# A change to a kernel

A Trainium2 kernel in raw Bass. Each change is traced through the code before it is run; then its result is given, and at the end why.

## The inputs

From the reference program:

~~~python
D_MODEL = 1024
BATCH = 1
SEQ = 256
DEPTH = 1
ATT_HEADS = 8
ATT_KV_HEADS = 2
ATT_HEAD_DIM = 64
ATT_GROUP = ATT_HEADS // ATT_KV_HEADS
WINDOW = 128
ATT_BLOCK = 128
RET_HEADS = 4
RET_KEY_DIM = 128
RET_VAL_DIM = 256
RET_CHUNK = 128
D_FF = -(-8 * D_MODEL // (3 * 256)) * 256
EPS = 1e-6
ATT_Q_W = ATT_HEADS * ATT_HEAD_DIM
ATT_KV_W = ATT_KV_HEADS * ATT_HEAD_DIM
RET_QK_W = RET_HEADS * RET_KEY_DIM
RET_V_W = RET_HEADS * RET_VAL_DIM
IN_WIDTHS = (ATT_Q_W, ATT_KV_W, ATT_KV_W, RET_QK_W, RET_QK_W, RET_V_W, RET_V_W, D_MODEL, D_MODEL)
D_IN = sum(IN_WIDTHS)
CHUNK = 64
MIX_A_WIDTH = D_MODEL // 2
MIX_B_WIDTH = D_MODEL - MIX_A_WIDTH
A_GROUPS = 8
A_GROUP_DIM = MIX_A_WIDTH // A_GROUPS
A_BLOCK = 128
B_HEADS = 8
B_HEAD_DIM = MIX_B_WIDTH // B_HEADS
B_LEFT_CHUNKS = 8
B_BAND = (B_LEFT_CHUNKS + 1) * CHUNK
REL_CLIP = 128
PEER_HEADS = 8
PEER_NKEYS = 128
PEER_EXPERTS = PEER_NKEYS * PEER_NKEYS
PEER_QDIM = 256
PEER_HALF = PEER_QDIM // 2
PEER_TOPK = 16
def setup_inputs(seed=0):
    out = dict(first_inputs(seed))
    for name, value in second_inputs(seed + 1).items():
        if name != "x":
            out[name + "_2"] = value
    return out
def setup_inputs(seed=0):
    import zlib
    import numpy as np
    out = dict(_drawn_inputs(seed))
    spreads = {}
    factors = {'norm_mix': 3.041,
     'att_sinks': 9.862,
     'ret_gn_gain': 6.869,
     'norm_ffn': 3.694,
     'ln_mix_g_2': 3.991,
     'gmlp_norm_g_2': 20.04,
     'q_norm_g_2': 8.0,
     'k_norm_g_2': 8.0,
     'rel_bias_2': 22.477,
     'ln_ffn_g_2': 64.0,
     'gmlp_b_s_2': 3.485}
    for name, (base, spread) in spreads.items():
        noise = np.random.default_rng([zlib.crc32(name.encode()), seed]).standard_normal(out[name].shape)
        drawn = base * np.exp(spread * noise) if base else spread * noise
        out[name] = __import__('jax').numpy.asarray(drawn.astype(out[name].dtype))
    for name, factor in factors.items():
        out[name] = (out[name] * factor).astype(out[name].dtype)
    return out
~~~

## The kernel

This version passes the check below. Parts that the changes do not touch are left out, as marked.

~~~python
import math
from contextlib import ExitStack
import concourse.bass as bass
from concourse import mybir
def two_block_kernel(
    nc, x, x_t, w_in, att_sinks, w_att_o, w_ret_o, w_out, norm_ffn, w_gate, w_up, w_down,
    final_norm, seam_cols, w_in_2, gmlp_norm_g_2, gmlp_ws_t, rel_bias_2,
    w_out_2, ln_ffn_g_2, peer_w_query_2, peer_keys_t, peer_uv, out,
):
    f32, f32r, u32 = mybir.dt.float32, mybir.dt.float32r, mybir.dt.uint32
    ALU, ACT, AX = mybir.AluOpType, mybir.ActivationFunctionType, mybir.AxisListType
    ds = bass.ds
    P = 128
    S, D = x.shape[1], x.shape[2]
    TB = S // P
    KD = D // P
# ... lines 17 to 24 left out
    NKEYS, TOPK, PEER_HEADS = 128, 16, 8
    HP = 2 * PEER_HEADS
    REL = rel_bias_2.shape[2]
    CHUNK = 512
# ... lines 29 to 35 left out
    C_IN, C_ATT, C_RET, C_OUT, C_FF, C_DOWN, C_IN2, C_OUT2, C_QUERY, C_END = 0, 12, 14, 16, 18, 29, 40, 45, 47, 51
    N_FF = FF // 256
    assert N_FF == C_DOWN - C_FF == C_IN2 - C_DOWN
    def numbered(*groups):
        at, first = 0, {}
        for name, count in groups:
            first[name] = at
            at += count
        return first
# ... lines 45 to 55 stand in the diff
    RS = numbered(("norm1", 1), ("ret", 1), ("norm2", 2), ("final", 2), ("band", 1), ("gate", 1), ("norm4", 2))
    NORM = numbered(("norm2", 1), ("norm3", 1), ("norm4", 1))
    HEAD_Q = CHUNK // 2
    M_SECOND = C_OUT2 + 1
    RIGHT_FILLED, LEFT_FILLED = C_OUT2 + 1, C_OUT2 + 2
    FILLED_FIRST, FILLED_SECOND = C_OUT2 + 3, C_OUT2 + 4
    FREED_OUT2 = [(C_OUT2 + 1) // 2 + 1, C_OUT2 // 2 + 1]
# ... lines 63 to 67 left out
    G_RET, G_BS, G_Q, G_K, G_MIX, G_COLS = 0, 8, 16, 17, 18, 32
    SC_MIX, SC_AQ, SC_FFN, SC_FINAL, SC_IN2, SC_PEER, SC_COLS = 0, 2, 4, 6, 8, 10, 12
# ... lines 70 to 75 left out
    with ctx:
        def sb(name, shape, dt=f32):
            return ctx.enter_context(nc.sbuf_tensor(name, shape, dt))
        def sem(name):
            return ctx.enter_context(nc.semaphore(name))
        RAW, BIG, ARENA = 4 * 2048, TB * IN1 + 512, 12288
        AT_RAW = 0
        AT_BIG = AT_RAW + RAW
        AT_ARENA = AT_BIG + BIG
        AT_SPARE = AT_ARENA + ARENA
# ... lines 86 to 89 left out
        ctx.enter_context(nc.sbuf_tensor("slab", [P, SLAB], f32))
        def at(name, offset, shape, dt=f32):
            return nc.alloc_sbuf_tensor_at(name, shape, dt, offset=slab_at + 4 * offset)
        x_sb = sb("x_sb", [P, TB, D])
        hT = [sb("hT_hi", [P, KD, S], f32r), sb("hT_lo", [P, KD, S], f32r)]
        gains_xT = sb("gains_xT", [P, G_COLS + TB * D])
        gains = gains_xT[:, 0:G_COLS]
        xn = gains_xT[:, G_COLS:G_COLS + TB * D].rearrange("p (b d) -> p b d", b=TB)
        w_both = at("w_both", AT_W, [P, 2, 4, 1024], f32r)
        w_split = [w_both[:, i] for i in range(2)]
        last_raw = at("last_raw", AT_W, [P, 2, 4, 1024])
        raw = at("raw", AT_RAW, [P, 2, 2, 2048])
        query_hi_at = at("query_hi", AT_RAW + 4096, [P, 4, 2, CHUNK], f32r)
        late_raw = at("late_raw", AT_LATE, [P, 4, 2, CHUNK])
        uv_at = [AT_BIG + 2 * D * i for i in range(4)] + [AT_ARENA + 8192, AT_SPARE, AT_BIG + 10240, AT_ARENA + 2048]
        uv_ring = [at(f"uv_ring{i}", uv_at[i], [P, 2 * D]) for i in range(RING)]
        proj = at("proj", AT_BIG, [P, TB, IN1])
        proj2 = at("proj2", AT_BIG, [P, TB, IN2])
        ffn_row = at("ffn_row", AT_BIG + 2048, [P, D])
        rel_toep = at("rel_toep", AT_BIG + TB * IN2, [P, HEADS, 256])
        final_row = at("final_row", AT_BIG + 7168, [P, D])
        peer_row = at("peer_row", AT_BIG + 10240, [P, D])
        gate_row = at("gate_row", AT_BIG + 11264, [P, HALF])
        junk = at("junk", AT_ARENA, [P, 8, CHUNK])
        probs_of = [at("probs0", AT_ARENA, [P, HEADS, P])[:], at("probs1", AT_ARENA + 1024, [P, HEADS, 2 * P])[:]]
        probs_t = at("probs_t", AT_ARENA + 3072, [P, 24, P])
# ... lines 116 to 128 left out
        out2_split = [[at(f"out2_{name}{q}", place, [P, 1024], f32r) for q, place in enumerate(places)] for name, places in (
            ("hi", (AT_BIG + 7168, AT_SPARE, AT_BIG + 5120, AT_BIG + 6144)),
            ("lo", (AT_ARENA + 8192, AT_ARENA + 9216, AT_ARENA, AT_SPARE + 1024)))]
        first_split = [[at(f"first_{name}{q}", place, [P, 2, HEAD_Q], f32r) for q, place in enumerate(places)] for name, places in (
# ... lines 133 to 149 left out
        iota16 = sb("iota16", [P, TOPK])
# ... lines 151 to 164 left out
        T = AT_BIG + 8192
        tk_work = at("tk_work", T, [P, 2 * P])
        tk_rest = at("tk_rest", T + 256, [P, 2 * P])
        cand = at("cand", T + 512, [P, TOPK * TOPK])
        cand_rest = at("cand_rest", T + 768, [P, TOPK * TOPK])
        hit = at("hit", T + 1024, [P, TOPK, TOPK])
        expert = [at(f"expert{i}", T + 1280 + TOPK * i, [P, TOPK], u32) for i in range(2)]
        diag = [at(f"diag{i}", T + 1536 + 128 * i, [P, P]) for i in range(4)]
        tk_top = sb("tk_top", [P, 2, TOPK])
        tk_ix = sb("tk_ix", [P, 2, TOPK], u32)
        tk_ixf = sb("tk_ixf", [P, 2, TOPK])
# ... lines 176 to 178 left out
        pos_f = sb("pos_f", [P, 2, TOPK])
        picked = sb("picked", [P, 2, TOPK])
        eidx_f = sb("eidx_f", [P, TOPK])
# ... lines 182 to 189 left out
        gemm = [ctx.enter_context(nc.psum_tensor(f"gemm{i}", [P, CHUNK], f32)) for i in range(4)]
# ... lines 191 to 207 left out
        g_filled = [sem("g_filled0"), sem("g_filled1")]
        g_free = [sem(f"g_free{i}") for i in range(4)]
        tr_hi = sem("tr_hi")
        tr_filled = sem("tr_filled")
# ... lines 212 to 216 left out
        normed = sem("normed")
        squared = sem("squared")
        final_ready = sem("final_ready")
        max_ready, exp_done, probs_ready = sem("max_ready"), sem("exp_done"), sem("probs_ready")
        sink_ready = sem("sink_ready")
        ret_kd_ready, ret_qd_ready, ret_ready = sem("ret_kd_ready"), sem("ret_qd_ready"), sem("ret_ready")
# ... lines 223 to 228 stand in the diff
        keys_landed = sem("keys_landed")
        v_landed = [sem("v_landed0"), sem("v_landed1")]
        half_added = sem("half_added")
        soft_ready, gelu_done, wgt_done, diag_ready = sem("soft_ready"), sem("gelu_done"), sem("wgt_done"), sem("diag_ready")
# ... lines 233 to 235 left out
        class Steps:
            def __init__(self, engine, own):
                self.engine, self.own, self.n = engine, own, 0
            def put(self, ins):
                ins.then_inc(self.own, 1)
                self.n = self.n + 1
            def settle(self):
                self.engine.wait_ge(self.own, self.n)
            def link(self, ins):
                self.put(ins)
                self.settle()
# ... lines 247 to 274 left out
        SQUARES = numbered(("norm1", 4), ("norm2", 4), ("final", 8), ("gate", 2), ("norm4", 4))
# ... lines 276 to 278 left out
        def _(sp):
            def load_x(b):
                sp.dma_start(x_sb[:, b, :], x[0, b * P:(b + 1) * P, :]).then_inc(x_landed[b], 16)
            def load_xt(piece, k, n):
                cols = slice(G_COLS + k * S if k else 0, G_COLS + (k + n) * S)
                sp.dma_start(gains_xT[:, cols], x_t[:, cols]).then_inc(xt_landed[piece], 16)
# ... lines 285 to 351 left out
            for half in range(2):
                sp.wait_ge(lo_ready, 4 * C_OUT2 + 2 * half + 2)
# ... lines 354 to 358 left out
            for q in range(4):
                if q < 3:
                    sp.wait_ge(w_used, 3 * (M_SECOND - 1) + q + 1)
                else:
                    sp.wait_ge(g_filled[1], RIGHT_FILLED)
# ... lines 364 to 371 left out
        def _(pool):
# ... lines 373 to 379 left out
            nc.gpsimd.iota(iota16[:], pattern=[[1, TOPK]], base=0, channel_multiplier=0, allow_small_or_imprecise_dtypes=True).then_inc(consts_made, 1)
# ... lines 381 to 406 left out
            LAST = TB * PEER_HEADS - 1
            def gather(k, par, width=2 * D):
                nc.gpsimd.indirect_dma_start(
                    out=uv_ring[k % RING][:, 0:width], out_offset=None, in_=peer_uv,
                    in_offset=bass.IndirectOffsetOnAxis(ap=expert[par][:, k:k + 1], axis=0),
                ).then_inc(row_landed[k % RING], 16)
            pool.wait_ge(expert_ready, 1)
            for k in range(TOPK):
# ... lines 415 to 437 stand in the diff
            for k in range(APART, TOPK):
                nc.gpsimd.indirect_dma_start(
                    out=uv_ring[k % RING][:, D:2 * D], out_offset=None, in_=peer_uv,
                    element_offset=D, in_offset=bass.IndirectOffsetOnAxis(ap=expert[1][:, k:k + 1], axis=0),
                ).then_inc(v_landed[k - APART], 16)
        @block.scalar
        def _(act):
            nc.scalar.preload_act_table(ACT.Sqrt)
            def hi(prev, par, landed_at, n=1024, quarters=range(4)):
                for q in quarters:
# ... lines 448 to 451 left out
                    else:
                        act.wait_ge(g_filled[1], prev + 1)
# ... lines 454 to 456 left out
            def squares(b, half, spill=None):
                cols = slice(half * CHUNK, (half + 1) * CHUNK)
                nc.scalar.activation(junk[:, 4 + 2 * b + half if spill is None else spill, :], x_sb[:, b, cols], ACT.Square, scale=D ** -0.5,
                                     accum_out=ss[:, 2 * b + half:2 * b + half + 1]).then_inc(squared, 1)
# ... lines 461 to 464 left out
            def residual_in(c, b):
                act.wait_ge(g_free[2 * (c % 2) + b], c // 2 + 1)
            def root_of(name, b):
                act.wait_ge(var_ready, RS[name] + b + 1)
                nc.scalar.activation(sd[:, b:b + 1], var[:, b:b + 1], ACT.Sqrt).then_inc(sd_ready, 1)
# ... lines 470 to 472 left out
            def tile_out(c, par, b, dst, func=ACT.Copy, scale=1.0, width=CHUNK):
                act.wait_ge(g_filled[b], c + 1)
                nc.scalar.activation(dst, gemm[2 * par + b][:, 0:width], func, scale=scale).then_inc(g_free[2 * par + b], 1)
            def pairs_out(c, par, dst, scale):
                for b in range(TB):
                    act.wait_ge(g_filled[b], c + 1)
# ... lines 479 to 484 left out
            def softmax_exp(first, b, heads=range(HEADS)):
                act.wait_ge(max_ready, first + b + 1)
# ... lines 487 to 489 left out
            def tr_out_copy(n, dst, rows=P, scale=1.0, tiles=4):
                act.wait_ge(tr_filled, n + 1)
                nc.scalar.activation(dst, trb[n % 2][0:rows, :].rearrange("p (k t) -> p k t", k=tiles), ACT.Copy, scale=scale).then_inc(tr_out[n % 2], 1)
# ... lines 493 to 508 left out
            def values_hi(b):
                m = MM[f"o_band_{b}"]
                act.wait_ge(g_filled[b], C_IN2 + 5)
                act.wait_ge(mm_filled, m + 1)
                nc.scalar.activation(hT[0][:, 4:8, b * P:(b + 1) * P], mmb[m % 2][:].rearrange("p (k t) -> p k t", k=4), ACT.Copy).then_inc(tr_hi, 1)
            def one_hi_columns(name, half, b):
                t = TR[name]
                act.wait_ge(tr_filled, t + 1)
                nc.scalar.activation(hT[0][:, 4 * half:4 * half + 4, b * P:(b + 1) * P], trb[t % 2][:].rearrange("p (k t) -> p k t", k=4),
                                     ACT.Copy).then_inc(tr_hi, 1)
# ... lines 519 to 529 left out
            for q in range(4):
                if q < 3:
                    act.wait_ge(xt_landed[q], 16)
                for k in (2 * q, 2 * q + 1):
                    nc.scalar.activation(hT[0][:, k, :], xT[:, k, :], ACT.Copy, scale=gains[:, G_MIX + k:G_MIX + k + 1]).then_inc(xt_hi, 1)
# ... lines 535 to 701 left out
            for b in range(TB):
                act.wait_ge(g_free[b], (C_IN2 + 2) // 2 + 1)
                nc.scalar.activation(xn[:, b, 0:HALF], proj2[:, b, HALF:D], ACT.Square, accum_out=ss[:, b:b + 1]).then_inc(squared, 1)
# ... lines 705 to 717 left out
            def out2_hi(quarters):
                for q in quarters:
                    act.wait_ge(w_landed[1][q // 2], landed(C_OUT2))
                    nc.scalar.activation(out2_split[0][q][:], raw[:, 1, q // 2, (q % 2) * 1024:(q % 2 + 1) * 1024], ACT.Copy).then_inc(out2_hi_ready, 1)
            def out2_main_hi(q):
                hi(C_OUT2 - 1, 0, landed(C_OUT2 + 1), quarters=(q,))
            def first_hi(quarters):
                for q in quarters:
                    act.wait_ge(w_landed[1][q // 2], landed(C_QUERY))
                    nc.scalar.activation(first_split[0][q][:], query_raw(0, q, FIRST_COLS), ACT.Copy).then_inc(first_hi_ready, 1)
            def query_hi(n, quarters):
                for q in quarters:
# ... lines 730 to 737 left out
                    else:
                        act.wait_ge(g_filled[1], FILLED_SECOND + n - 1 if n else RIGHT_FILLED)
# ... lines 740 to 772 left out
            def first_query():
                scaled("norm4", 1)
                act.wait_ge(g_filled[0], FILLED_FIRST)
                nc.scalar.activation(neg_dist[:], gemm[2][:, 0:HEAD_Q], ACT.Copy, scale=query_scale(0)).then_inc(g_free[2], 1)
# ... lines 777 to 784 left out
                nc.scalar.activation(tk_work[:], mmb[m % 2][:, 0:2 * P], ACT.Copy).then_inc(mm_out[m % 2], 1)
            def second_out():
                act.wait_ge(g_filled[0], FILLED_SECOND)
                nc.scalar.activation(qp[:, 0, HEAD_Q:CHUNK], gemm[2][:, HEAD_Q:CHUNK], ACT.Copy, scale=query_scale(0)).then_inc(g_free[2], 1)
# ... lines 789 to 796 left out
            def queries_out(n, b):
                scaled("norm4", b + 1)
                act.wait_ge(g_filled[b], FILLED_SECOND + n)
                nc.scalar.activation(qp[:, b, :], gemm[2 + b][:], ACT.Copy, scale=query_scale(b)).then_inc(g_free[2 + b], 1)
# ... lines 801 to 807 left out
                at = b * PEER_HEADS + 2 * n
                mm_out_copy(query_score(n, b), peer_sc[:, at:at + 2, :].rearrange("p n k -> p (n k)"))
            def best_exp(n, par):
                act.wait_ge(best_ready, n + 1)
# ... lines 812 to 830 stand in the diff
                    if k == TOPK - 2 and exp_next:
                        best_exp(n + 1, 1 - par)
                    act.wait_ge(row_dotted, n * TOPK + (k + 1))
                    nc.scalar.activation(hid_g[par][:, k:k + 1], hid[par][:, k:k + 1], ACT.Gelu_apprx_tanh,
# ... lines 835 to 866 left out
        def _(dve):
# ... lines 868 to 877 left out
            def lo_columns(name, jobs=range(4), gain=None):
                for n in jobs:
# ... lines 880 to 882 left out
                    if gain is None:
                        V.tensor_tensor(hT[1][:, 4 * half:4 * half + 4, b * P:(b + 1) * P], trb[t % 2][:].rearrange("p (k t) -> p k t", k=4),
                                        hT[0][:, 4 * half:4 * half + 4, b * P:(b + 1) * P].bitcast(f32), ALU.subtract).then_inc(tr_out[t % 2], 1)
                    else:
                        for k in range(4):
                            g = gain + 4 * half + k
                            ins = V.scalar_tensor_tensor(out=hT[1][:, 4 * half + k, b * P:(b + 1) * P], in0=trb[t % 2][:, k * P:(k + 1) * P],
# ... lines 890 to 892 left out
            def one_lo_columns(name, half, b):
                t = TR[name]
                dve.wait_ge(tr_hi, SPLIT[name] + 1)
                cols = slice(b * P, (b + 1) * P)
                V.tensor_tensor(hT[1][:, 4 * half:4 * half + 4, cols], trb[t % 2][:].rearrange("p (k t) -> p k t", k=4),
                                hT[0][:, 4 * half:4 * half + 4, cols].bitcast(f32), ALU.subtract).then_inc(tr_out[t % 2], 1)
# ... lines 899 to 901 left out
            def inverse_root(at, width, job, dst=None, done=None):
# ... lines 903 to 911 left out
                ins = V.tensor_tensor(r if dst is None else dst, r, t, ALU.mult)
# ... lines 913 to 919 left out
            def variance(name, b):
                dve.wait_ge(squared, SQUARES[name] + (4 if b else 2 if name == "norm4" else 3))
                V.tensor_scalar(var[:, b:b + 1], ss[:, 2 * b:2 * b + 1], ss[:, 2 * b + 1:2 * b + 2], EPS, ALU.add, ALU.add).then_inc(var_ready, 1)
            def gained(b, half, row):
                cols = slice(half * CHUNK, (half + 1) * CHUNK)
                V.tensor_tensor(xn[:, b, cols], x_sb[:, b, cols], row[:, cols], ALU.mult).then_inc(normed, 1)
            for q in range(4):
                for k in (2 * q, 2 * q + 1):
                    dve.wait_ge(xt_hi, k + 1)
                    V.scalar_tensor_tensor(out=hT[1][:, k, :], in0=xT[:, k, :], scalar=gains[:, G_MIX + k:G_MIX + k + 1],
                                           in1=hT[0][:, k, :].bitcast(f32), op0=ALU.mult, op1=ALU.subtract).then_inc(xt_split, 1)
                for k in (2 * q, 2 * q + 1):
                    dve.wait_ge(first_k_hi, k + 1)
                    ins = V.tensor_tensor(first_part_of(w_split[1], k), first_raw(k), first_part_of(w_split[0], k).bitcast(f32), ALU.subtract)
                    ins.then_inc(lo_ready if k % 2 else first_k_lo, 1)
            lo_at(1, n=512)
            dve.wait_ge(squared, SQUARES["norm1"] + 4)
# ... lines 937 to 962 left out
            def alibi_scores(jobs):
                for n in jobs:
# ... lines 965 to 967 left out
                    for h in range(hn):
                        ins = V.scalar_tensor_tensor(out=probs_of[b][:, h0 + h, :], in0=neg_dist[:, 2 * P - w:2 * P], scalar=slopes[h0 + h],
# ... lines 970 to 986 left out
            for b in range(TB):
                ins = V.tensor_tensor(sink_e[:, b, :], sinks[:], mx[:, b, :], ALU.subtract)
# ... lines 989 to 1010 left out
            for h in range(RH):
# ... lines 1012 to 1015 left out
                for c in range(TB):
                    ins = V.scalar_tensor_tensor(out=ret_s[:, h, c, :], in0=mmb[m % 2][:, c * P:(c + 1) * P], scalar=RET_SCALE,
# ... lines 1018 to 1043 left out
            V.tensor_scalar(var[:, 0:TB * RH], mv[:, :, 1], EPS, None, ALU.add).then_inc(var_ready, 1)
# ... lines 1045 to 1065 left out
            for n in range(2):
                if n == 1:
                    lo_at(14)
                for b in range(TB):
                    dve.wait_ge(g_filled[b], C_ATT + n + 1)
                    dve.wait_ge(g_free[2 * n + b], 5)
                    ga = proj[:, b, GA + n * CHUNK:GA + (n + 1) * CHUNK]
                    V.tensor_tensor(ga, gemm[2 * n + b][:], ga, ALU.mult).then_inc(g_free[2 * n + b], 1)
            for n in range(2):
                lo_at(15 + n)
                for b in range(TB):
                    dve.wait_ge(g_filled[b], C_RET + n + 1)
                    gr = proj[:, b, GR + n * CHUNK:GR + (n + 1) * CHUNK]
                    V.tensor_tensor(gr, gemm[2 * n + b][:], gr, ALU.mult).then_inc(g_free[2 * n + b], 1)
                for b in range(TB):
                    dve.wait_ge(g_free[2 * n + b], (C_RET + n) // 2 + 1)
# ... lines 1082 to 1091 stand in the diff
                    else:
                        ins = V.scalar_tensor_tensor(out=xs, in0=xs, scalar=scales[:, scale + b:scale + b + 1], in1=gemm[2 * p + b][:], op0=ALU.mult, op1=ALU.add)
                    ins.then_inc(g_free[2 * p + b], 1)
            def norm_behind(name, c, row, at, scale=None):
                dve.wait_ge(g_free[2 * (1 - c % 2)], (c - 1) // 2 + 1)
                gained(0, 0, row)
                residual(c, 1, (0,), scale)
# ... lines 1099 to 1156 left out
            def down_in(b, halves=range(2)):
                dve.wait_ge(g_filled[b], C_IN2)
                for n in halves:
                    xs = x_sb[:, b, n * CHUNK:(n + 1) * CHUNK]
                    V.tensor_tensor(xs, gemm[2 * n + b][:], xs, ALU.add).then_inc(g_free[2 * n + b], len([c for c in range(C_DOWN, C_IN2) if c % 2 == n]))
            def times_gain(b):
                dve.wait_ge(tr_filled, TR["norm3"] + 2 * b + 2)
                dve.wait_ge(squared, SQUARES["final"] + 2 * (b + 1))
                for n in range(2):
                    cols = slice(n * CHUNK, (n + 1) * CHUNK)
                    V.tensor_tensor(x_sb[:, b, cols], x_sb[:, b, cols], final_row[:, cols], ALU.mult).then_inc(final_ready, 1)
# ... lines 1168 to 1176 left out
            dve.wait_ge(squared, SQUARES["final"] + 4)
# ... lines 1178 to 1180 left out
            first, v, s2 = scales[:, SC_FINAL:SC_FINAL + TB], var[:, 2:2 + TB], newton[:, 4:4 + TB]
            inverse_root(0, TB, RS["final"], dst=first)
            in2_lo(1, quarters=(2,))
            dve.wait_ge(squared, SQUARES["final"] + 8)
# ... lines 1185 to 1187 left out
            V.tensor_scalar(v, s2, EPS, None, ALU.add).then_inc(var_ready, 1)
            in2_lo(1, quarters=(3,))
            inverse_root(2, TB, RS["final"] + 1, dst=s2)
            V.tensor_tensor(scales[:, SC_IN2:SC_IN2 + TB], s2, first, ALU.mult).then_inc(scale_ready, 1)
# ... lines 1192 to 1198 left out
            V.tensor_scalar(var[:, 0:32], ss[:, 0:32], 1.0 / HD, EPS, ALU.mult, ALU.add).then_inc(var_ready, 1)
            inverse_root(0, 32, RS["band"])
            for b in range(TB):
                qk = proj2[:, b, D:2 * D].rearrange("p (n h d) -> p n h d", n=2, d=HD)
                each = rstd[:, 0:32].rearrange("p (n b h) -> p n b h", n=2, b=TB)[:, :, b, :]
                V.tensor_tensor(qk, qk, each.unsqueeze(3).to_broadcast([P, 2, HEADS, HD]), ALU.mult).then_inc(qk_normed, 1)
# ... lines 1205 to 1231 left out
            dve.wait_ge(squared, SQUARES["gate"] + 2)
            V.tensor_scalar(var[:, 0:TB], ss[:, 0:TB], 1.0 / HALF, EPS, ALU.mult, ALU.add).then_inc(var_ready, 1)
# ... lines 1234 to 1239 left out
            def band_probs(b, part=0, parts=1):
# ... lines 1241 to 1246 left out
                V.tensor_tensor(heads(probs_of[b]), heads(probs_of[b]), heads(sums.to_broadcast([P, HEADS, (b + 1) * P])), ALU.mult).then_inc(probs_ready, 1)
            def values_lo(b):
                m = MM[f"o_band_{b}"]
                dve.wait_ge(tr_hi, SPLIT[f"values_{b}"] + 1)
                cols = slice(b * P, (b + 1) * P)
                V.tensor_tensor(hT[1][:, 4:8, cols], mmb[m % 2][:].rearrange("p (k t) -> p k t", k=4), hT[0][:, 4:8, cols].bitcast(f32),
                                ALU.subtract).then_inc(mm_out[m % 2], 1)
            def gate_out(n):
                m = MM["gate"] + n
                dve.wait_ge(mm_filled, MM["gate"] + 2)
                for b in range(TB):
                    ins = V.tensor_tensor(proj2[:, b, HALF + 4 * n * HD:HALF + 4 * (n + 1) * HD].rearrange("p (g c) -> p g c", g=4),
# ... lines 1259 to 1264 left out
            def gated(b):
# ... lines 1266 to 1268 left out
                V.tensor_tensor(proj2[:, b, 0:HALF], proj2[:, b, 0:HALF], proj2[:, b, HALF:D], ALU.mult).then_inc(gated_ready, 1)
            def out2_lo(quarters):
                for q in quarters:
                    dve.wait_ge(out2_hi_ready, q + 1)
                    V.tensor_tensor(out2_split[1][q][:], raw[:, 1, q // 2, (q % 2) * 1024:(q % 2 + 1) * 1024],
                                    out2_split[0][q][:].bitcast(f32), ALU.subtract).then_inc(out2_lo_ready, 1)
            def out2_main_lo(q):
                lo(C_OUT2 - 1, 0, quarters=(q,))
            def first_lo(quarters):
                for q in quarters:
                    dve.wait_ge(first_hi_ready, q + 1)
                    V.tensor_tensor(first_split[1][q][:], query_raw(0, q, FIRST_COLS), first_split[0][q][:].bitcast(f32),
# ... lines 1281 to 1289 stand in the diff
                inverse_root(b, 1, RS["norm4"] + b, dst=scales[:, SC_PEER + b:SC_PEER + b + 1], done=scale_ready)
            def query_lo(n, q):
                dve.wait_ge(hi_ready, 4 * (M_SECOND + n - 1) + q + 1)
                if n == 1 and q < 3:
                    dve.wait_ge(w_used, 3 * M_SECOND + q + 1)
                elif n == 1:
                    dve.wait_ge(g_filled[1], FILLED_SECOND)
# ... lines 1297 to 1335 left out
            def selection(n, par, scores=()):
                halves = [slice(a * P, (a + 1) * P) for a in range(2)]
# ... lines 1338 to 1342 left out
                def first_tops():
                    for bank, count in scores:
                        dve.wait_ge(mm_out[bank], count)
# ... lines 1346 to 1376 left out
                def experts():
# ... lines 1378 to 1383 left out
                    for a in range(2):
                        me.put(V.tensor_tensor(hits[a], hits[a], tk_ixf[:, a, :].unsqueeze(1).to_broadcast([P, TOPK, TOPK]), ALU.mult))
                    me.settle()
                    for a in range(2):
                        me.put(V.tensor_reduce(picked[:, a, :], hits[a], axis=AX.X, op=ALU.add))
                    me.settle()
                    me.link(V.scalar_tensor_tensor(out=eidx_f[:], in0=picked[:, 0, :], scalar=float(NKEYS), in1=picked[:, 1, :], op0=ALU.mult, op1=ALU.add))
                    V.tensor_copy(expert[par][:], eidx_f[:]).then_inc(expert_ready, 1)
# ... lines 1392 to 1405 stand in the diff
                values = tk_rest if eight else tk_work
                halves = [slice(a * P, (a + 1) * P) for a in range(2)]
                cols = slice(8 * eight, 8 * eight + 8)
                me.settle()
                dve.sem_inc(dve_held, 1)
                for a in range(2):
                    me.put(V.max(tk_top[:, a, cols], values[:, halves[a]]))
                me.settle()
# ... lines 1414 to 1421 stand in the diff
                return V.tensor_tensor(out.rearrange("p (i j) -> p i j", i=n), tk_top[:, 0, 0:n].unsqueeze(2).to_broadcast([P, n, n]),
                                       tk_top[:, 1, 0:n].unsqueeze(1).to_broadcast([P, n, n]), ALU.add)
            def first_eight():
                me.settle()
                me.put(V.tensor_copy(tk_ixf[:, :, 0:EIGHT], tk_ix[:, :, 0:EIGHT]))
                me.put(sums(corner, EIGHT))
# ... lines 1428 to 1440 stand in the diff
                me.link(sums(cand[:], TOPK))
                me.put(V.tensor_copy(cand[:].rearrange("p (i j) -> p i j", i=TOPK)[:, 0:EIGHT, 0:EIGHT], corner_rest.rearrange("p (i j) -> p i j", i=EIGHT)))
            def second_eight():
                me.settle()
                dve.sem_inc(dve_held, 1)
                me.put(V.max(best[0][:, EIGHT:TOPK], cand[:]))
# ... lines 1447 to 1450 left out
            def dots(n, par, b, rows):
                for k in rows:
                    dve.wait_ge(row_landed[k % RING], n * 32 + 16 * (k // RING + 1))
                    u_row = uv_ring[k % RING][:, 0:D]
                    V.tensor_tensor_reduce(out=u_row, in0=u_row, in1=xn[:, b, :], scale=1.0, scalar=0.0, op0=ALU.mult,
                                           op1=ALU.add, accum_out=hid[par][:, k:k + 1]).then_inc(row_dotted, 1)
# ... lines 1457 to 1471 left out
            def first_tile_out():
                dve.wait_ge(row_free, RING + ROWS)
                for n in range(2):
                    cols = slice(n * CHUNK, (n + 1) * CHUNK)
                    ins = V.tensor_tensor(xn[:, 0, cols], gemm[n][:], x_sb[:, 0, cols], ALU.add)
# ... lines 1477 to 1479 left out
            def last_tile_out():
# ... lines 1481 to 1487 left out
                me.link(V.tensor_tensor(right, gemm[3][:], right, ALU.add))
                V.scalar_tensor_tensor(out=xn[:, 1, CHUNK:D], **weighed(APART + 1)).then_inc(out_ready, 1)
                dve.wait_ge(half_added, 1)
                V.tensor_tensor(xn[:, 1, 0:CHUNK], gemm[2][:], x_sb[:, 1, 0:CHUNK], ALU.add).then_inc(out_ready, 1)
            def scored(m):
                return [(m % 2, m // 2 + 1)]
            for bank, count in scored(MM["first_s"]):
# ... lines 1495 to 1510 stand in the diff
                steps = me.n
                expert_head(n, n % 2, 0, scores=late_scores.get(n, ()), first_at=2 if n == 1 else 0, after=remainders.get(n, {}), then={} if n else {0: lambda: peer_scale(1)})
            PER = me.n - steps
            with dve.Fori(0, 3) as i:
# ... lines 1515 to 1523 left out
        def _(pe):
# ... lines 1525 to 1536 left out
            def turn(n, sources, rows=P):
                bank = tr_bank(n)
# ... lines 1539 to 1541 left out
            def three(bank, act_k, w, b, first, last):
                cols = slice(b * P, (b + 1) * P)
                nc.tensor.matmul(bank, act_k[0][:, cols], w[0], start=first, stop=False)
                nc.tensor.matmul(bank, act_k[0][:, cols], w[1], start=False, stop=False)
                return nc.tensor.matmul(bank, act_k[1][:, cols], w[0], start=False, stop=last)
            def done(q, b, ins):
                if q == 3:
                    ins.then_inc(g_filled[b], 1)
# ... lines 1550 to 1579 left out
            def norm_columns(name, b):
                def rows(n, half, b):
                    pe.wait_ge(normed, 4 * NORM[name] + n + 1)
# ... lines 1583 to 1646 left out
            def mix_values(p_name, o_name, values, tiles=range(TB)):
                for b in tiles:
                    for n in ((0, 1), (2, 3, 4, 5))[b]:
                        tr_ready(TR[p_name] + n)
                    bank = mm_bank(MM[o_name] + b)
# ... lines 1652 to 1657 left out
            def ret_scores(heads):
                for h in heads:
                    tr_ready(TR["ret_qk"] + h)
                    bank = mm_bank(MM["ret_s"] + h)
# ... lines 1662 to 1667 left out
            def ret_state():
# ... lines 1669 to 1671 left out
                for n in range(2):
                    bank = mm_bank(MM["ret_state"] + n)
# ... lines 1674 to 1678 left out
            def ret_out(heads):
# ... lines 1680 to 1683 left out
                for h in heads:
                    pe.wait_ge(ret_qd_ready, h + 1)
                    mm_ready(MM["ret_s"] + h)
                    bank = mm_bank(MM["ret_o"] + h)
# ... lines 1688 to 1749 left out
            for b in range(TB):
                for f, q in [(f, q) for f in (9, 10) for q in range(4)] if b == 0 else [(f, q) for q in range(4) for f in (9, 10)]:
# ... lines 1752 to 1756 left out
                    cols = slice((f - 9) * CHUNK, (f - 8) * CHUNK)
                    last = three(gemm[2 * n + b][:], [a[:, 2 * f + k, :] for a in ffT], [w[:, q, cols] for w in w_split], b, False, f == 10 and k == 1)
                    if f == 10 and q == 3:
                        last.then_inc(g_filled[b], 2)
# ... lines 1761 to 1783 left out
            def band_values(b, pairs=range(PAIRS)):
# ... lines 1785 to 1789 left out
                bank = mm_bank(MM[f"o_band_{b}"])
# ... lines 1791 to 1798 left out
            def gate():
                pe.wait_ge(gate_v_ready, TB)
                pe.wait_ge(ws_masked, 1)
                for n in range(2):
                    bank = mm_bank(MM["gate"] + n)
                    for g in range(4):
                        at = HALF + (4 * n + g) * HD
                        last = nc.tensor.matmul(bank[:, g * P:(g + 1) * P], ws_t[:, 4 * n + g, :], proj2[:, :, at:at + HD], start=True, stop=True)
# ... lines 1807 to 1809 left out
                turn(TR[f"mixed_0{b}"], [proj2[:, b, i * P:(i + 1) * P] for i in range(4)])
            def mixed_ready(q, b):
                if q == 0:
                    tr_ready(TR[f"mixed_0{b}"])
# ... lines 1814 to 1838 stand in the diff
                    pe.wait_ge(g_free[b], (C_IN2 + 4) // 2 + 1)
                mixed_ready(q, b)
# ... lines 1841 to 1853 stand in the diff
            def query_part(n, q, b):
                pe.wait_ge(lo_ready, 4 * (M_SECOND + n) + q + 1)
                if q == 0:
                    pe.wait_ge(g_free[2 + b], FREED_SECOND[b] + n - 1)
                done(q, b, steps(gemm[2 + b][:], lambda i, q, j: query_main(i, n, q)[:, j, :], q, b))
# ... lines 1859 to 1861 left out
            def score_query(n, b):
                tr_ready(TR["q_0_1"] if n == 0 else TR[f"q_{n}"] + b)
                bank = mm_bank(MM["s_0_1"] if n == 0 else MM[f"s_{n}"] + b)
# ... lines 1865 to 1882 left out
            tr_ready(TR["first_q"])
            pe.wait_ge(keys_landed, 16)
            bank = mm_bank(MM["first_s"])
            for i, turned_q in enumerate((age, q_pos)):
                last = nc.tensor.matmul(bank[:, i * P:(i + 1) * P], turned_q[:], keys_t[:, i, :], start=True, stop=True)
            last.then_inc(mm_filled, 1)
# ... lines 1889 to 1909 stand in the diff
                    last_head = end and b == TB - 1
                    if last_head and k >= APART:
                        pe.wait_ge(v_landed[k - APART], 16)
                    for n in range(1 if last_head and k >= APART else 2):
                        last_row = (APART - 1 if n else TOPK - 1) if last_head else TOPK - 1
                        last = nc.tensor.matmul(gemm[2 * b + n][:], diag[k % 4][:], uv_ring[k % RING][:, D + n * CHUNK:D + (n + 1) * CHUNK],
# ... lines 1916 to 1973 left out
~~~

## The check

Each version is built for the chip and then run in the instruction-level simulator with its race detector on. The run must end, and the outputs must be finite and agree with the reference within bounds. A version can fail by a data race, a semaphore race, a deadlock, NaN or inf, wrong values, a read of memory that it has not written, or a refusal by the build. The simulator fills memory that was never written with NaN and refuses most reads of bytes that still belong to an earlier tile.

## Change 1, to the kernel above

~~~diff
--- before.py
+++ after.py
@@ -45,11 +45,11 @@
     TR = numbered(("q_att", 2), ("k_att", 1), ("ret_qk", 4), ("p_att", 6),
                   ("ret", 4), ("merged", 4), ("norm2", 4), ("ff", 11), ("norm3", 4),
                   ("qk_band", 4), ("p_0", 2), ("p_1a", 2), ("mixed_00", 1), ("p_1b", 2), ("norm4_00", 1), ("mixed_01", 1),
-                  ("norm4_10", 1), ("first_q", 1), ("norm4_01", 1), ("second_q", 1), ("norm4_11", 1),
+                  ("norm4_10", 1), ("first_q", 1), ("norm4_11", 1), ("norm4_01", 1), ("second_q", 1),
                   ("q_0_1", 1), ("q_1", 2), ("q_2", 2), ("q_3", 2))
     P_BAND = [TR["p_0"], TR["p_0"] + 1, TR["p_1a"], TR["p_1a"] + 1, TR["p_1b"], TR["p_1b"] + 1]
     SPLIT = numbered(("att", 2), ("ret", 4), ("merged", 4), ("norm2", 4), ("ff", 11), ("norm3", 4), ("values_0", 1), ("mixed_00", 1), ("norm4_00", 1),
-                     ("norm4_10", 1), ("mixed_01", 1), ("values_1", 1), ("norm4_01", 1), ("norm4_11", 1))
+                     ("norm4_10", 1), ("mixed_01", 1), ("values_1", 1), ("norm4_11", 1), ("norm4_01", 1))
     MM = numbered(("s_att", 6), ("ret_s", 4), ("o_att", 2), ("ret_state", 2), ("ret_o", 4),
                   ("s_band", 6), ("o_band_0", 1), ("gate", 2), ("o_band_1", 1), ("first_s", 1), ("second_s", 1), ("s_0_1", 1),
                   ("s_1", 2), ("s_2", 2), ("s_3", 2))
@@ -223,6 +223,7 @@
         merged_ready, ff_silu_ready = sem("merged_ready"), sem("ff_silu_ready")
         gate_v_ready, gated_ready, qk_normed = sem("gate_v_ready"), sem("gated_ready"), sem("qk_normed")
         rel_filled, rel_stored, rel_loaded = sem("rel_filled"), sem("rel_stored"), sem("rel_loaded")
+        out2_half = sem("out2_half")
         expert_ready, best_ready, gexp_done = sem("expert_ready"), sem("best_ready"), sem("gexp_done")
         row_free, row_dotted = sem("row_free"), sem("row_dotted")
         row_landed = [sem(f"row_landed{i}") for i in range(RING)]
@@ -415,23 +416,27 @@
                 pool.wait_ge(row_free, k + 1)
                 if k == 0:
                     pool.wait_ge(mm_filled, MM["o_band_1"] + 1)
+                if k == 1:
+                    pool.wait_ge(expert_ready, 2)
                 if k == 2:
+                    pool.wait_ge(out2_half, 1)
+                if k == 3:
                     pool.wait_ge(g_filled[1], LEFT_FILLED)
                 if k == 6:
                     pool.wait_ge(g_filled[1], FILLED_FIRST)
                 if k == 8:
-                    pool.wait_ge(expert_ready, 2)
+                    pool.wait_ge(expert_ready, 3)
                 if k == 7:
                     pool.wait_ge(squared, ALL_SQUARES)
                 gather(k, 0)
             with pool.Fori(0, PEER_HEADS - 1) as i:
                 for j in range(2):
-                    pool.wait_ge(expert_ready, i * 2 + (j + 3))
+                    pool.wait_ge(expert_ready, i * 2 + (j + 4))
                     for k in range(TOPK):
                         pool.wait_ge(row_free, i * (2 * TOPK) + ((j + 1) * TOPK + k + 1))
                         pool.sem_inc(pool_held, 1)
                         gather(k, 1 - j)
-            pool.wait_ge(expert_ready, LAST + 2)
+            pool.wait_ge(expert_ready, LAST + 3)
             for k in range(TOPK):
                 pool.wait_ge(row_free, LAST * TOPK + k + 1)
                 gather(k, 1, 2 * D if k < APART else D)
@@ -812,19 +817,20 @@
                 nc.scalar.activation(g_exp[par][:], best[par][:], ACT.Exp, bias=neg_best[par][:], accum_out=g_sum[par][:]).then_inc(gexp_done, 1)
             first_query()
             query_hi(0, range(4))
-            second_out()
+            residual_in(C_OUT2 + 1, 1)
+            act.wait_ge(squared, SQUARES["norm4"] + 2)
+            squares(1, 1, 5)
+            one_hi_columns("norm4_11", 1, 1)
             residual_in(C_OUT2, 1)
-            act.wait_ge(squared, SQUARES["norm4"] + 2)
             squares(1, 0, 4)
             one_hi_columns("norm4_01", 0, 1)
+            root_of("norm4", 1)
+            second_out()
+            nc.scalar.preload_act_table(ACT.Exp)
             second_columns()
-            residual_in(C_OUT2 + 1, 1)
-            squares(1, 1, 5)
             best_exp(0, 0)
-            one_hi_columns("norm4_11", 1, 1)
+            nc.scalar.preload_act_table(ACT.Gelu_apprx_tanh)
             second_scores()
-            root_of("norm4", 1)
-            nc.scalar.preload_act_table(ACT.Gelu_apprx_tanh)
             def weigh(n, par, b, exp_next=True, after={}):
                 act.wait_ge(soft_ready, n + 1)
                 for k in range(TOPK):
@@ -1082,10 +1088,10 @@
                     ga = proj[:, b, GA + n * CHUNK:GA + (n + 1) * CHUNK]
                     V.tensor_tensor(ga, ga, proj[:, b, GR + n * CHUNK:GR + (n + 1) * CHUNK], ALU.add).then_inc(merged_ready, 1)
                 lo_columns("merged", (2 * n, 2 * n + 1))
-            def residual(c, n, tiles=range(TB), scale=None):
+            def residual(c, n, tiles=range(TB), scale=None, ready=None):
                 p = c % 2
                 for b in tiles:
-                    dve.wait_ge(g_filled[b], c + 1)
+                    dve.wait_ge(g_filled[b], c + 1 if ready is None else ready)
                     xs = x_sb[:, b, n * CHUNK:(n + 1) * CHUNK]
                     if scale is None:
                         ins = V.tensor_tensor(xs, gemm[2 * p + b][:], xs, ALU.add)
@@ -1281,9 +1287,7 @@
                                     ALU.subtract).then_inc(first_lo_ready, 1)
             def out2_row(b, half):
                 c = C_OUT2 + half
-                if b == 1:
-                    dve.wait_ge(g_filled[b], LEFT_FILLED)
-                residual(c, half, (b,), scale=SC_FINAL)
+                residual(c, half, (b,), scale=SC_FINAL, ready=None if b == 0 else RIGHT_FILLED if half else LEFT_FILLED)
                 dve.wait_ge(g_free[2 * (c % 2) + b], c // 2 + 1)
                 gained(b, half, peer_row)
             def peer_scale(b):
@@ -1392,14 +1396,14 @@
                 return (first_tops, first_numbers, lambda: tops(1, tk_rest), second_numbers, first_best, first_places, second_best, second_places, experts)
             def experts_of(par, lo, hi, side=TOPK):
                 r, w, c = slice(lo, hi), hi - lo, slice(0, side)
+                both = hit[:].rearrange("p i j -> p (i j)")[:, 0:2 * w * side].rearrange("p (a w s) -> p a w s", a=2, w=w)
+                shape = [P, 2, w, side]
                 me.put(V.tensor_scalar(pos_ij[:, 0, r], pos[:, r], 4 if side == TOPK else 3, None, ALU.logical_shift_right))
                 me.link(V.tensor_scalar(pos_ij[:, 1, r], pos[:, r], side - 1, None, ALU.bitwise_and))
                 me.link(V.tensor_copy(pos_f[:, :, r], pos_ij[:, :, r]))
-                for a in range(2):
-                    me.link(V.tensor_tensor(hit[:, r, c], iota16[:, c].unsqueeze(1).to_broadcast([P, w, side]),
-                                            pos_f[:, a, r].unsqueeze(2).to_broadcast([P, w, side]), ALU.is_equal))
-                    me.link(V.tensor_tensor(hit[:, r, c], hit[:, r, c], tk_ixf[:, a, c].unsqueeze(1).to_broadcast([P, w, side]), ALU.mult))
-                    me.link(V.tensor_reduce(picked[:, a, r], hit[:, r, c], axis=AX.X, op=ALU.add))
+                me.link(V.tensor_tensor(both, iota16[:, c].unsqueeze(1).unsqueeze(1).to_broadcast(shape), pos_f[:, :, r].unsqueeze(3).to_broadcast(shape), ALU.is_equal))
+                me.link(V.tensor_tensor(both, both, tk_ixf[:, :, c].unsqueeze(2).to_broadcast(shape), ALU.mult))
+                me.link(V.tensor_reduce(picked[:, :, r], both, axis=AX.X, op=ALU.add))
                 me.link(V.scalar_tensor_tensor(out=eidx_f[:, r], in0=picked[:, 0, r], scalar=float(NKEYS), in1=picked[:, 1, r], op0=ALU.mult, op1=ALU.add))
                 V.tensor_copy(expert[par][:, r], eidx_f[:, r]).then_inc(expert_ready, 1)
             def both_halves(eight):
@@ -1414,8 +1418,6 @@
                 dve.sem_inc(dve_held, 1)
                 for a in range(2):
                     me.put(V.max_index(tk_ix[:, a, cols], tk_top[:, a, cols], values[:, halves[a]]))
-                    if eight == 0:
-                        me.put(V.match_replace(tk_rest[:, halves[a]], tk_top[:, a, cols], values[:, halves[a]], -3.0e38))
             EIGHT = TOPK // 2
             corner, corner_rest = cand_rest[:, 0:EIGHT * EIGHT], cand_rest[:, EIGHT * EIGHT:2 * EIGHT * EIGHT]
             def sums(out, n):
@@ -1428,13 +1430,18 @@
                 me.settle()
                 dve.sem_inc(dve_held, 1)
                 me.put(V.max(best[0][:, 0:EIGHT], corner))
+                me.put(V.scalar_tensor_tensor(out=eidx_f[:, 0:1], in0=tk_ixf[:, 0, 0:1], scalar=float(NKEYS), in1=tk_ixf[:, 1, 0:1], op0=ALU.mult, op1=ALU.add))
                 me.settle()
+                V.tensor_copy(expert[0][:, 0:1], eidx_f[:, 0:1]).then_inc(expert_ready, 1)
                 dve.sem_inc(dve_held, 1)
                 me.link(V.max_index(pos[:, 0:EIGHT], best[0][:, 0:EIGHT], corner))
-                experts_of(0, 0, EIGHT, side=EIGHT)
-            def whole_grid():
+                experts_of(0, 1, EIGHT, side=EIGHT)
+            def without_first_eight():
                 dve.sem_inc(dve_held, 1)
                 me.put(V.match_replace(corner_rest, best[0][:, 0:EIGHT], corner, -3.0e38))
+                for a in range(2):
+                    me.put(V.match_replace(tk_rest[:, a * P:(a + 1) * P], tk_top[:, a, 0:EIGHT], tk_work[:, a * P:(a + 1) * P], -3.0e38))
+            def whole_grid():
                 both_halves(1)
                 me.settle()
                 me.put(V.tensor_copy(tk_ixf[:, :, EIGHT:TOPK], tk_ix[:, :, EIGHT:TOPK]))
@@ -1495,16 +1502,17 @@
                 dve.wait_ge(mm_out[bank], count)
             both_halves(0)
             first_eight()
+            out2_row(1, 1)
             for q in range(4):
                 query_lo(0, q)
+            one_lo_columns("norm4_11", 1, 1)
+            without_first_eight()
+            out2_row(1, 0)
             whole_grid()
-            out2_row(1, 0)
-            out2_row(1, 1)
+            variance("norm4", 1)
+            one_lo_columns("norm4_01", 0, 1)
             second_eight()
-            one_lo_columns("norm4_01", 0, 1)
             experts_of(0, 8, TOPK)
-            one_lo_columns("norm4_11", 1, 1)
-            variance("norm4", 1)
             late_scores = {0: scored(MM["second_s"]), 1: scored(MM["s_1"]), 3: scored(MM["s_2"]), 5: scored(MM["s_3"]), 7: scored(MM["s_3"] + 1)}
             remainders = {0: {4 + 2 * q: (1, q) for q in range(4)}, 1: {9 + 2 * q: (2, q) for q in range(4)}, 3: {9 + 2 * q: (3, q) for q in range(4)}}
             for n in range(PEER_HEADS):
@@ -1814,25 +1822,29 @@
                 if q == 2:
                     mm_ready(MM[f"o_band_{b}"])
             def norm4_columns(half, b):
-                pe.wait_ge(normed, 4 * (NORM["norm4"] - 1) + 2 * b + half + 1)
+                pe.wait_ge(normed, 4 * (NORM["norm4"] - 1) + 2 * b + (half if b == 0 else 1 - half) + 1)
                 turn(TR[f"norm4_{half}{b}"], [xn[:, b, half * CHUNK + i * P:half * CHUNK + (i + 1) * P] for i in range(4)])
             product_at(C_IN2 + 4, by_tile=True, before={
                 (0, 0): lambda: score_band((4, 5)), (1, 0): lambda: turn_band_probs((0, 1)), (3, 0): lambda: band_values(0),
                 (0, 1): lambda: (turn_band_probs((2, 3)), gate()), (2, 1): lambda: mixed_columns(0),
                 (3, 1): lambda: turn_band_probs((4, 5))})
-            def steps(bank, w, q, b, ks=(0, 1)):
+            def steps(bank, w, q, b, ks=(0, 1), first=0, final=3):
                 for j in ks:
-                    last = three(bank, [a[:, 2 * q + j, :] for a in hT], [w(i, q, j) for i in range(2)], b, q == 0 and j == 0, q == 3 and j == 1)
+                    last = three(bank, [a[:, 2 * q + j, :] for a in hT], [w(i, q, j) for i in range(2)], b, q == first and j == 0, q == final and j == 1)
                 return last
             def filled(q, b, ins):
                 if q == 3:
                     ins.then_inc(g_filled[b], 1)
-            def out2_a(q, b):
+            def out2_a(q, b, first=0, final=3):
                 pe.wait_ge(out2_lo_ready, q + 1)
-                if q == 0:
+                if q == first:
                     pe.wait_ge(g_free[2 + b], (C_IN2 + 3) // 2 + 1)
                 mixed_ready(q, b)
-                filled(q, b, steps(gemm[2 + b][:], lambda i, q, j: out2_split[i][q][:, j * CHUNK:(j + 1) * CHUNK], q, b))
+                last = steps(gemm[2 + b][:], lambda i, q, j: out2_split[i][q][:, j * CHUNK:(j + 1) * CHUNK], q, b, first=first, final=final)
+                if q == final:
+                    last.then_inc(g_filled[b], 1)
+                if b == 1 and q == 3:
+                    last.then_inc(out2_half, 1)
             def out2_b(q, b, ks=(0, 1)):
                 pe.wait_ge(lo_ready, 4 * C_OUT2 + q + 1)
                 if q == 0:
@@ -1841,13 +1853,15 @@
                 last = steps(gemm[b][:], lambda i, q, j: w_split[i][:, q, j * CHUNK:(j + 1) * CHUNK], q, b, ks)
                 if 1 in ks:
                     done(q, b, last)
-            def first_part(q, b):
+            def first_part(q, b, first=0, final=3):
                 pe.wait_ge(first_lo_ready, q + 1)
-                if q == 0:
+                if q == first:
                     pe.wait_ge(g_free[2 + b], FREED_OUT2[1])
                 if q % 2 == 0:
                     tr_ready(TR[f"norm4_{q // 2}{b}"])
-                filled(q, b, steps(gemm[2 + b][:, 0:HEAD_Q], lambda i, q, j: first_split[i][q][:, j, :], q, b))
+                last = steps(gemm[2 + b][:, 0:HEAD_Q], lambda i, q, j: first_split[i][q][:, j, :], q, b, first=first, final=final)
+                if q == final:
+                    last.then_inc(g_filled[b], 1)
             def second_part(q, b):
                 pe.wait_ge(lo_ready, 4 * M_SECOND + q + 1)
                 done(q, b, steps(gemm[2 + b][:, HEAD_Q:CHUNK], lambda i, q, j: w_split[i][:, q, j * HEAD_Q:(j + 1) * HEAD_Q], q, b))
@@ -1889,21 +1903,25 @@
             out2_b(0, 1, (1,))
             for q in range(1, 4):
                 out2_b(q, 1)
+            for q in (2, 3, 0, 1):
+                if q == 0:
+                    norm4_columns(1, 1)
+                out2_a(q, 1, 2, 1)
             for q in range(4):
-                out2_a(q, 1)
-            for q in range(4):
+                if q == 3:
+                    norm4_columns(0, 1)
                 second_part(q, 0)
-            norm4_columns(0, 1)
+            for q in (2, 3):
+                first_part(q, 1, 2, 1)
             pe.wait_ge(g_free[2], FREED_SECOND[0])
             turn(TR["second_q"], [qp[:, 0, HEAD_Q + i * P:HEAD_Q + (i + 1) * P] for i in range(2)])
-            norm4_columns(1, 1)
+            for q in (0, 1):
+                first_part(q, 1, 2, 1)
             tr_ready(TR["second_q"])
             bank = mm_bank(MM["second_s"])
             for i in range(2):
                 last = nc.tensor.matmul(bank[:, i * P:(i + 1) * P], qpT[:, 2 + i, 0:P], keys_t[:, 2 + i, :], start=True, stop=True)
             last.then_inc(mm_filled, 1)
-            for q in range(4):
-                first_part(q, 1)
             def add_rows(b, i, begin=False, end=False, after={}, first=0, rows=TOPK, at=0):
                 for k in range(first, first + rows):
                     pe.wait_ge(diag_ready, i * rows + (b * ROWS + (k + 1 if rows == TOPK else at + k - first + 1)))
~~~

### Trace

1. The hunks in diff order:
- `TR`/`SPLIT`: `norm4_11` moves ahead of `norm4_01`; `second_q` follows both.
- New semaphore `out2_half`.
- Pool: gather waits on `expert_ready` rise by one; `k == 1` gets its own wait; `k == 2` waits `out2_half`; `k == 3` waits `LEFT_FILLED`.
- ScalarE: tile 1's squares and columns run right half first; `root_of` runs before `second_out`; an Exp preload is added.
- `residual` takes `ready`; `out2_row(1, half)` waits per half.
- `experts_of` does both sides in one 4-D op on `hit`.
- The `match_replace` calls move to `without_first_eight`; expert 0 is made early.
- VectorE tail is reordered.
- PE: `norm4_columns` counts swap for b = 1; `steps`, `out2_a`, `first_part` take `first`/`final`; call order changes.

2. Turn order. PE issues first_q, then `norm4_columns(1, 1)` at q == 0 of the out2_a loop, `norm4_columns(0, 1)` before `second_part(3, 0)`, then second_q. That is the new `TR` order, so `tr_filled` numbers match. With first_q on parity p, norm4_11 is on 1-p, norm4_01 on p and second_q on 1-p; q_0_1 keeps its number. `SPLIT` needs ScalarE to make norm4_11's hi before norm4_01's: it calls `one_hi_columns("norm4_11", 1, 1)` first. VectorE's lo calls are in that order too, so `tr_out` rises in order on each bank.

3. `normed`. VectorE runs `out2_row(1, 1)` before `out2_row(1, 0)`. For b = 1, half 1 waits base + 2 + 0 + 1 = base + 3, half 0 waits base + 4. For b = 0 the old base + 1 and base + 2 remain. They agree.

4. Fill counts. With C_OUT2 = 45, tile 1's out2_b raises `g_filled[1]` to 46 = RIGHT_FILLED, out2_a to 47 = LEFT_FILLED, first_part to 48 = FILLED_FIRST. `out2_row(1, 1)` has c = 46, p = 0 and reads gemm[1], which out2_b wrote, after 46. `out2_row(1, 0)` has c = 45, p = 1 and reads gemm[3] after 47. The following waits are `g_free[1]` >= 24 and `g_free[3]` >= 23. Bank gemm[1] is read while PE writes gemm[3], a different bank.

5. Accumulation. `out2_a(q, 1, 2, 1)` runs q = 2, 3, 0, 1: start at q = 2, j = 0; stop at q = 1, j = 1, with the increment there. The `g_free[3]` wait is at q == first = 2. The norm4_11 transposes between go to `trb`, another bank, so gemm[3]'s written bits stay. `first_part(q, 1, 2, 1)` has the same shape; its split by the second_q turn also uses a `trb` bank. The tile-0 calls have default 0 and 3.

6. Is hT overwritten while out2_a still needs it? norm4_11 writes `hT[:, 4:8]` for tile 1, and out2_a q = 2, 3 read exactly k = 4..7. ScalarE waits `tr_filled` of the norm4_11 turn, queued after those matmuls; the Trainium skill's TensorE page states that matmuls start and complete in program order. q = 0, 1 read k = 0..3, which norm4_01 replaces; its turn follows all of out2_a. VectorE's lo write follows `tr_hi`. The question closes for both halves.

7. Squares earlier than out2_a's end: `squares(1, 1, 5)` writes junk row 5, ARENA+2560..3072. The out2 pieces in ARENA are 0..1024, 8192..9216 and 9216..10240; no overlap. probs1 occupies ARENA+1024..3072, but its turns precede o_band_1 and RIGHT_FILLED. x_sb's right half is final after `g_free[1]` 24.

8. Gather 2 before LEFT_FILLED: slot 2 is BIG+4096..6144. It overlaps out2 hi piece 2 at 5120..6144, whose tile-1 reads are q = 2. `out2_half` rises on q = 3's last matmul, after them. Tile 0 never increments it, since `b == 1` is required. proj2, five chunks wide, ends at BIG+5120, and its values went to o_band_1 earlier. Slot 3 is 6144..8192, over hi pieces 3 and 0; q = 0 is still open at `out2_half`, and `k == 3` waits LEFT_FILLED. Slots 4 and 5 hold lo 0, 1 and hi 1, lo 3 and follow it. Slot 6 covers peer_row; FILLED_FIRST comes after both tile-1 `gained` calls.

9. Expert counts: head 0 now increments at column 0, at 1..7 and at 8..15, so three. k = 0 waits 1, k = 1..7 wait 2, k >= 8 wait 3. In the loop i = 0, j = 0 needs 4, the last i = 6, j = 1 needs 17; LAST + 3 = 18 for the sixteenth head, whose total is 3 + 15 = 18.

10. Is expert 0 right? Both top lists descend, so the largest sum is corner (0, 0), and `tk_ixf[:, 0, 0:1]*128 + tk_ixf[:, 1, 0:1]` is its index. `tk_ixf` is put before the `settle` preceding `max`; the product is settled before the copy to `expert[0][:, 0:1]`. Columns 1..7 come from `experts_of(0, 1, 8, side=8)`, disjoint bytes.

11. The merged ops: w = 7, side 8 needs 2*7*8 = 112 floats; w = 8, side 16 needs 256, exactly `hit`. Operands are [P, 2, w, side], three free dims, the count the kept qk scaling uses. `iota16` broadcasts over both outer dims, `pos_f` over side, `tk_ixf` over w. The reduce yields [P, 2, w], matching `picked[:, :, r]`. Every op is linked, so the read-after-write hazard of the VectorE page is covered.

12. Moved `match_replace`: `tk_work` and `tk_top[0:8]` are settled in `first_eight`. `tk_rest` and `corner_rest` are first read in `whole_grid`, and `both_halves(1)` begins with `settle`. No printed writer touches `tk_work` in between: the ScalarE copy into it was already consumed.

13. Could the new order hang? After LEFT_FILLED PE needs `lo_ready` from `query_lo(0, q)`, which VectorE runs after `out2_row(1, 1)`, needing only RIGHT_FILLED. VectorE then waits norm4_11's hi: ScalarE gets its `g_free[1]` and the turn without later work. `out2_row(1, 0)` needs LEFT_FILLED, already queued on PE, and feeds `norm4_columns(0, 1)`. ScalarE squares the left half, makes norm4_01's hi, then `root_of` waits `var_ready`; `variance` waits only those squares. PE has meanwhile finished second_part and `first_part(2..3, 1)`, whose inputs are norm4_11 and `g_free[3]`. `second_out` writes the part of `qp` that the second_q turn reads and raises the `g_free[2]` it waits for; norm4_01's lo feeds `first_part(0..1, 1)`; `second_columns` then feeds second_s. `best_exp` follows VectorE's `second_eight`, which waits nothing later. No cycle appears.

14. Remaining spots: `first_split`'s places are left out, but no gather below k = 6 runs earlier against it than before except k = 2, which already preceded FILLED_FIRST. The preloads sit before their functions, and Copy is in every set by the ScalarE page. The riskiest new access is gather 2 over out2 hi piece 2, closed by `last.then_inc(out2_half, 1)` at q == 3. The forecast is a pass, with residual risk in unprinted lines.

Verdict before the run: it passes the check (chance of passing: 84 in 100).

### Result

The version passed the check.

## Why change 1 passed

A near version failed with a data race:

~~~text
RaceCondition: Single-core race (core 0)
WRITE(hT_hi) without proper synchronization with prior op READ(hT_hi) which is PE instruction #2303, but this WRITE is only synchronized with PE instructions through #2301.
Prior Instruction I-7832 :  PE Matmult out=[dt.float32@gemm3_set:[[512, 128], [1, 512]]] in=[dt.float32r@out2_lo2_90_set:[[1024, 128], [1, 512]], dt.float32r@hT_hi_set+1152:[[2048, 128], [1, 128]]] start_tensor_calc=False stop_tensor_calc=False tile_size=(128, 128) tile_position=(0, 0) 
[cut]
~~~

From that version to this one:

~~~diff
--- before.py
+++ after.py
@@ -102,5 +102,5 @@
         query_hi_at = at("query_hi", AT_RAW + 4096, [P, 4, 2, CHUNK], f32r)
         late_raw = at("late_raw", AT_LATE, [P, 4, 2, CHUNK])
-        uv_at = [AT_BIG, AT_BIG + 2048, AT_ARENA + 8192, AT_BIG + 4096, AT_BIG + 6144, AT_SPARE, AT_BIG + 10240, AT_ARENA + 2048]
+        uv_at = [AT_BIG + 2 * D * i for i in range(4)] + [AT_ARENA + 8192, AT_SPARE, AT_BIG + 10240, AT_ARENA + 2048]
         uv_ring = [at(f"uv_ring{i}", uv_at[i], [P, 2 * D]) for i in range(RING)]
         proj = at("proj", AT_BIG, [P, TB, IN1])
@@ -1836,12 +1836,13 @@
                 if q == 3:
                     ins.then_inc(g_filled[b], 1)
-            def out2_a(q, b):
+            def out2_a(q, b, first=0, final=3):
                 pe.wait_ge(out2_lo_ready, q + 1)
-                if q == 0:
+                if q == first:
                     pe.wait_ge(g_free[2 + b], (C_IN2 + 3) // 2 + 1)
                 mixed_ready(q, b)
-                last = steps(gemm[2 + b][:], lambda i, q, j: out2_split[i][q][:, j * CHUNK:(j + 1) * CHUNK], q, b)
-                filled(q, b, last)
-                if b == 1 and q == 1:
+                last = steps(gemm[2 + b][:], lambda i, q, j: out2_split[i][q][:, j * CHUNK:(j + 1) * CHUNK], q, b, first=first, final=final)
+                if q == final:
+                    last.then_inc(g_filled[b], 1)
+                if b == 1 and q == 3:
                     last.then_inc(out2_half, 1)
             def out2_b(q, b, ks=(0, 1)):
@@ -1903,8 +1904,8 @@
             for q in range(1, 4):
                 out2_b(q, 1)
-            for q in range(4):
-                if q == 2:
+            for q in (2, 3, 0, 1):
+                if q == 0:
                     norm4_columns(1, 1)
-                out2_a(q, 1)
+                out2_a(q, 1, 2, 1)
             for q in range(4):
                 if q == 3:
~~~

The easiest break is reusing tile 1's half of `hT` for the norm4 columns while `out2_a` still reads it. `one_hi_columns("norm4_11", 1, 1)` overwrites `hT[0][:, 4:8, ...]`, and among the printed waits only `tr_filled` of that turn covers the reads of `out2_a`. PE must therefore issue the matmuls of k = 4..7 before it issues the turn. `for q in (2, 3, 0, 1)` with `if q == 0: norm4_columns(1, 1)` does this: q = 2, 3 use k = 4..7, the turn follows, and q = 0, 1 use k = 0..3. `out2_a(q, 1, 2, 1)` moves start, the bank wait, stop and the fill increment to match.

The near version turned norm4_11 at `if q == 2` of `range(4)`, before the readers of k = 4..7. Its message names that read: `hT_hi_set+1152` is 4*256 + 128, so k = 4 in tile 1, multiplied with `out2_lo2` into `gemm3`, which is q = 2. The WRITE was ordered through PE #2301 only and the read is #2303. The writer is cut; likely it is ScalarE's norm4_11 copy.

The deciding rule comes from the code and message: a wait on a turn covers only PE work up to that turn. The TensorE page's in-order matmul completion makes the new order sufficient. `out2_half` moved with it, to q = 3.

The trace in hindsight. The forecast was right. Step 6 decided it: the norm4_11 turn follows the matmuls of q = 2, 3, and norm4_01's follows all of `out2_a`. The near run bears out the first of these; norm4_01's turn stands in the same place in both versions. Recounted without change: fills 46, 47, 48; `g_free` 24 and 23; expert waits 4, 17, 18; `hit` needs 112 and 256; slot 2 at BIG+4096..6144. One remark is too narrow: step 14 excepts only k = 2, but gather 0 may also start earlier, since column 0 now raises `expert_ready` before `max_index`; it still waits on nothing of tile 1's `first_part`, as before. Step 12 (other writers of `tk_work`), step 14 (places of `first_split`) and step 8's remark that proj2's values were used earlier rested on left-out lines. The pass settles in the simulator the hang question of step 13 and those doubts; a chip run is not run.

To carry over. When a transpose moves into a reduction whose operand buffer its result will overwrite, list the slices each reduction step reads, check that every reader of the overwritten slice is issued before the transpose the writer waits on, and move the start, stop and fill points with the new order.
